# A change to a kernel

A Trainium2 kernel in Tile. Each change is traced through the code before it is run; then its result is given, and at the end why.

## The inputs

From the reference program:

~~~python
D_MODEL = 2048
BATCH = 1
SEQ = 256
DEPTH = 1
CHUNK = 64
Q_BLOCK = 128
D_PLE = 256
EPS = 1e-6
POOL_WIDTH = D_MODEL // 2
POOL_WINDOWS = (2, 4, 8, 16)
POOL_GROUPS = len(POOL_WINDOWS)
POOL_GROUP_WIDTH = POOL_WIDTH // POOL_GROUPS
V_HEAD = 128
MLA_HEADS = (D_MODEL // 2) // V_HEAD
MLA_WIDTH = MLA_HEADS * V_HEAD
QK_NOPE = 128
QK_ROPE = 64
QK_HEAD = QK_NOPE + QK_ROPE
Q_LORA = 512
KV_LORA = 512
ROPE_THETA = 10000.0
MIX_WIDTH = POOL_WIDTH + MLA_WIDTH
IN_COLS = POOL_WIDTH + Q_LORA + KV_LORA + QK_ROPE
PEER_HEADS = 8
PEER_NKEYS = 128
PEER_EXPERTS = PEER_NKEYS * PEER_NKEYS
PEER_DKEY = 256
PEER_HALF = PEER_DKEY // 2
PEER_TOPK = 16
PEER_TOK_BLOCK = 128
kernel_name = "hybrid_pool_mla_peer_ple"
_drawn_inputs = setup_inputs
def setup_inputs(seed: int = 0) -> dict:
    key = jax.random.key(seed)
    ks = jax.random.split(key, 24)
    f32 = jnp.float32
    def nrm(k, shape, scale):
        return jax.random.normal(k, shape, f32) * scale
    def gain(k, n):
        return 1.0 + 0.02 * jax.random.normal(k, (DEPTH, n), f32)
    x = jax.random.normal(ks[0], (BATCH, SEQ, D_MODEL), f32)
    p = jax.random.normal(ks[1], (DEPTH, BATCH, SEQ, D_PLE), f32)
    offs = jax.random.randint(ks[2], (BATCH, 1), 0, 4096, dtype=jnp.int32)
    positions = offs + jnp.arange(SEQ, dtype=jnp.int32)[None, :]
    return {
        "x": x,
        "p": p,
        "positions": positions,
        "mix_norm_gain": gain(ks[3], D_MODEL),
        "w_in": nrm(ks[4], (DEPTH, D_MODEL, IN_COLS), D_MODEL ** -0.5),
        "w_pool": nrm(ks[5], (DEPTH, POOL_GROUPS, POOL_GROUP_WIDTH, POOL_GROUP_WIDTH), POOL_GROUP_WIDTH ** -0.5),
        "pool_scale": 1.0 + 0.1 * jax.random.normal(ks[6], (DEPTH, POOL_WIDTH), f32),
        "q_lat_gain": gain(ks[7], Q_LORA),
        "kv_lat_gain": gain(ks[8], KV_LORA),
        "w_uq": nrm(ks[9], (DEPTH, Q_LORA, MLA_HEADS * QK_HEAD), Q_LORA ** -0.5),
        "w_ukv": nrm(ks[10], (DEPTH, KV_LORA, MLA_HEADS * (QK_NOPE + V_HEAD)), KV_LORA ** -0.5),
        "q_norm_gain": gain(ks[11], QK_HEAD),
        "k_norm_gain": gain(ks[12], QK_HEAD),
        "w_out": nrm(ks[13], (DEPTH, MIX_WIDTH, D_MODEL), MIX_WIDTH ** -0.5),
        "ffn_norm_gain": gain(ks[14], D_MODEL),
        "w_pq": nrm(ks[15], (DEPTH, D_MODEL, PEER_HEADS * PEER_DKEY), D_MODEL ** -0.5),
        "sub_k1": nrm(ks[16], (DEPTH, PEER_HEADS, PEER_NKEYS, PEER_HALF), PEER_HALF ** -0.5),
        "sub_k2": nrm(ks[17], (DEPTH, PEER_HEADS, PEER_NKEYS, PEER_HALF), PEER_HALF ** -0.5),
        "expert_u": nrm(ks[18], (DEPTH, PEER_EXPERTS, D_MODEL), D_MODEL ** -0.5),
        "expert_v": nrm(ks[19], (DEPTH, PEER_EXPERTS, D_MODEL), PEER_HEADS ** -0.5),
        "ple_norm_gain": gain(ks[20], D_MODEL),
        "w_ple_gate": nrm(ks[21], (DEPTH, D_MODEL, D_MODEL), D_MODEL ** -0.5),
        "w_ple_proj": nrm(ks[22], (DEPTH, D_PLE, D_MODEL), D_PLE ** -0.5),
    }
def setup_inputs(seed=0):
    import zlib
    import numpy as np
    out = dict(_drawn_inputs(seed))
    spreads = {}
    factors = {'mix_norm_gain': 3.13,
     'q_lat_gain': 8.0,
     'kv_lat_gain': 6.905,
     'q_norm_gain': 8.0,
     'k_norm_gain': 7.628,
     'ffn_norm_gain': 14.696,
     'ple_norm_gain': 64.0}
    for name, (base, spread) in spreads.items():
        noise = np.random.default_rng([zlib.crc32(name.encode()), seed]).standard_normal(out[name].shape)
        drawn = base * np.exp(spread * noise) if base else spread * noise
        out[name] = __import__('jax').numpy.asarray(drawn.astype(out[name].dtype))
    for name, factor in factors.items():
        out[name] = (out[name] * factor).astype(out[name].dtype)
    return out
~~~

## The kernel

This version passes the check below. Parts that the changes do not touch are left out, as marked.

~~~python
from collections import deque
import numpy as np
import concourse.bass as bass
import concourse.tile as tile
from concourse import mybir
F32 = mybir.dt.float32
F32R = mybir.dt.float32r
BF16 = mybir.dt.bfloat16
I32 = mybir.dt.int32
U32 = mybir.dt.uint32
AF = mybir.ActivationFunctionType
OP = mybir.AluOpType
AX = mybir.AxisListType
PSUM = bass.MemoryType.PSUM
DRAM = bass.MemoryType.DRAM
P = 128
T = 256
D = 2048
KT = D // P
EPS = 1e-6
NH = 8
NE = 128
TOPK = 16
NEG = -3.0e38
MASK = -1.0e30
CAPS = (33, 32, 32)
TILE0 = (0, CAPS[0], CAPS[0] + CAPS[1])
# ... lines 28 to 34 stand in the diff
    def __init__(self, nc, pool, units, loads=2, splits=2):
        self.nc, self.pool, self.units = nc, pool, units
        self.loads, self.splits = loads, splits
        self.raw = {}
        self.parts = [(u, i) for u, (_, cols, parts, _) in enumerate(units) for i in range(parts)]
        self.ready = deque()
        self.n_load = self.n_split = self.n_got = 0
        self.end = len(units)
    def load(self, upto):
        while self.n_load < min(upto + 1, self.end):
            src, cols, parts, by_part = self.units[self.n_load]
            if callable(src):
                self.raw[self.n_load] = src()
                self.n_load += 1
                continue
            raw = self.pool.tile([P, 2048], F32, name="raw", tag="raw")
            w = cols // parts
            if by_part:
                for i in range(parts):
                    self.nc.scalar.dma_start(raw[:, i * w:(i + 1) * w], src[:, i * w:(i + 1) * w])
            else:
                self.nc.sync.dma_start(raw[:, :cols], src)
            self.raw[self.n_load] = raw
            self.n_load += 1
    def split(self, upto):
        while self.n_split < min(upto + 1, len(self.parts)):
            u, i = self.parts[self.n_split]
            if u >= self.end:
                break
            self.load(u)
            _, cols, parts, _ = self.units[u]
            w = cols // parts
            r = self.raw[u][:, i * w:(i + 1) * w]
            hi = self.pool.tile([P, 1024], F32R, name="hi", tag="hi")
            lo = self.pool.tile([P, 1024], F32R, name="lo", tag="lo")
            self.nc.scalar.copy(hi[:, :w], r)
            self.nc.vector.tensor_tensor(lo[:, :w], r, hi[:, :w].bitcast(F32), op=OP.subtract)
            self.ready.append((hi[:, :w], lo[:, :w], w))
            self.n_split += 1
    def get(self):
        u, _ = self.parts[self.n_got]
        self.load(u + self.loads)
        self.split(self.n_got + self.splits)
        self.n_got += 1
        return self.ready.popleft()
def emit(tc, a):
    nc = tc.nc
    pe, act, dve, pool, sp = nc.tensor, nc.scalar, nc.vector, nc.gpsimd, nc.sync
    def f32(x):
        return x.bitcast(F32)
    def open_pool(**kw):
        cm = tc.tile_pool(bufs=1, **kw)
# ... lines 87 to 91 left out
    strm_cm = tc.tile_pool(name="stream", bufs=3)
    strm = strm_cm.__enter__()
    ps_cm = tc.tile_pool(name="ps", bufs=8, space=PSUM)
    psp = ps_cm.__enter__()
    dram_cm, dramp = open_pool(name="dram", space=DRAM)
    coefD = dramp.tile([ROWS + 1, T], F32, name="coefD")
    flag = const.tile([1, 1], I32, name="flag")
    s2_cm, s2 = open_pool(name="s2")
    def bank():
        return psp.tile([P, 512], F32, name="bank", tag="bank")
    units = []
    def unit(src, cols=2048, parts=2, by_part=False):
        units.append((src, cols, parts, by_part))
    for g in range(4):
        unit(a["w_in_q"][g], parts=4 if g == 0 else 2, by_part=g == 0)
    for c in range(2):
        for g in range(4):
            unit(a["w_in_kv"][c, g], 1152)
    for c in range(3):
        unit(a["w_uq"][c])
    for c in range(4):
        unit(a["w_ukv"][c])
    for c in range(2):
        for g in range(4):
            unit(a["w_in_p"][c, g])
    unit(a["w_pool"])
    for half in range(2):
        for n in range(4):
            for g in (2 * half, 2 * half + 1):
# ... lines 121 to 134 stand in the diff
        c = max(range(3), key=lambda c: (todo[c][1] - todo[c][0]) / total[c])
        order.append((c, todo[c][0]))
        todo[c][0] += 1
    order += [(2, CAPS[2] - 2), (2, CAPS[2] - 1)]
    for n in range(4):
        for g in range(4):
# ... lines 141 to 147 stand in the diff
            if side:
                side.popleft()()
    def flush():
        while side:
            side.popleft()()
    def mm3(ps, ah, al, bh, bl, start, stop):
        pe.matmul(ps, ah, bh, start=start, stop=False)
        pe.matmul(ps, ah, bl, start=False, stop=False)
        pe.matmul(ps, al, bh, start=False, stop=stop)
    def split_scaled(hi, lo, src, scale):
        act.activation(hi, src, AF.Copy, scale=scale)
        dve.scalar_tensor_tensor(lo, src, scale, f32(hi), op0=OP.mult, op1=OP.subtract)
    def split(hi, lo, src):
        act.copy(hi, src)
        dve.tensor_tensor(lo, src, f32(hi), op=OP.subtract)
    def evac_scaled(dst, ps, scale):
        act.activation(dst, ps, AF.Copy, scale=scale)
    def tok_mm(kts, n, lhs, psl, after=None, t_major=False):
        lh, ll = lhs
        kts = list(kts)
        i = 0
        part = 0
        while i < len(kts):
            wh, wl, w = feed.get()
# ... lines 172 to 174 left out
            order = [(j, t) for j in range(k) for t in range(2)]
            if t_major:
                order = [(j, t) for t in range(2) for j in range(k)]
            for j, t in order:
                kt = kts[i + j]
                ts = slice(t * P, (t + 1) * P)
                mm3(psl[t][:, :n], lh[:, kt, ts], ll[:, kt, ts], whv[:, j, :], wlv[:, j, :],
                    start=(i + j == 0), stop=(i + j == len(kts) - 1))
            i += k
            (after or hook)(*((part,) if after else ()))
            part += 1
    def feat_mm(bh, bl, ps, after):
        for i in range(2):
            wh, wl, _ = feed.get()
            whv = wh.rearrange("p (k n) -> p k n", n=P)
            wlv = wl.rearrange("p (k n) -> p k n", n=P)
            for j in range(8):
                kt = 8 * i + j
                mm3(ps[:, :T], whv[:, j, :], wlv[:, j, :], bh[:, kt, :], bl[:, kt, :],
                    start=(kt == 0), stop=(kt == KT - 1))
            if i == 0:
                after(0)
# ... lines 197 to 199 left out
    h = [fr.tile([P, D], F32, name=f"h{t}") for t in range(2)]
    f1_cm, f1 = open_pool(name="front1")
    gx = f1.tile([P, 64 + T], F32, name="gx", tag="qkr", bufs=2)
    sp.dma_start(gx, a["gains_x0"])
    warm = f1.tile([P, 512], F32, name="warm", tag="junk", bufs=2)[:, 0:8]
# ... lines 205 to 210 left out
    def load_x(g):
        xr = f1.tile([P, 4, T], F32, name="xr", tag="xr", bufs=2)
        if g == 0:
            sp.dma_start(xr[:, 1, :], a["xT"][:, 1, :])
            sp.dma_start(xr[:, 2:4, :], a["xT"][:, 2:4, :])
        else:
            sp.dma_start(xr, a["xT"][:, 4 * g:4 * g + 4, :])
        return xr
    def split_x(g, xr):
        for i in range(4):
            kt = 4 * g + i
            src = gx[:, 64:] if kt == 0 else xr[:, i, :]
            split_scaled(xH[:, kt, :], xL[:, kt, :], src, g_mix[:, kt:kt + 1])
    feed.load(0)
# ... lines 225 to 229 left out
    pool.affine_select(out=ident, in_=ident, compare_op=OP.not_equal, fill=1.0, base=0,
                       pattern=[[-1, P]], channel_multiplier=1)
    nhalf = const.tile([P, 8], F32, name="nhalf")
    pool.memset(nhalf, -0.5)
    def rsqrt_mean(dst, ss, n, tmp_pool):
        w = dst.shape[-1]
        v = tmp_pool.tile([P, 8], F32, name="rs_v", tag="rs_v", bufs=4)
        dve.tensor_scalar(v[:, :w], ss, 1.0 / n, EPS, op0=OP.mult, op1=OP.add)
        pool.tensor_tensor(dst, v[:, :w], nhalf[:, :w], op=OP.pow)
    zp = [f1.tile([P, 1024], F32, name=f"zp{t}", tag="zp", bufs=2) for t in range(2)]
# ... lines 240 to 243 left out
    def junk(n, dt=F32):
        return f1.tile([P, 512], F32, name="junk", tag="junk", bufs=2)[:, :n]
    def x_stats(t, q):
        act.activation(junk(512), h[t][:, 512 * q:512 * (q + 1)], AF.Square, accum_out=ssx[:, t, q:q + 1])
    psl = [bank(), bank()]
# ... lines 249 to 257 left out
    tok_mm(range(KT), 512, (xH, xL), psl, after=after_q)
    pos = f1.tile([P, 2], I32, name="pos")
    sp.dma_start(pos, a["pos"])
    invf = f1.tile([P, 32], F32, name="invf")
    sp.dma_start(invf, a["inv_freq"])
    qkg = f1.tile([P, 2, 64], F32, name="qkg")
    sp.dma_start(qkg, a["rope_gain"])
    qkn = f1.tile([P, 2], F32, name="qkn")
    sp.dma_start(qkn, a["nope_gain"])
    mrow = f1.tile([1, 2, P], BF16, name="mrow")
    pool.memset(mrow[:, 0, 0:64], 1.0)
    pool.memset(mrow[:, 0, 64:P], 0.0)
# ... lines 270 to 276 stand in the diff
    cL = s2.tile([P, 8, T], F32R, name="cL", tag="yL")
    ssl = f1.tile([P, 2, 2], F32, name="ssl")
    rl = f1.tile([P, 2, 2], F32, name="rl")
    sskr = f1.tile([P, 2], F32, name="sskr")
    zl = [f1.tile([P, 1024], F32, name=f"zl{t}", tag="xr", bufs=2) for t in range(2)]
    for t in range(2):
        act.copy(zl[t][:, 0:512], psl[t])
        sp.dma_start(h[t], a["x"][t * P:(t + 1) * P, :])
    def x_norm():
        for t in range(2):
            dve.tensor_reduce(ss1[:, t:t + 1], ssx[:, t, :], axis=AX.X, op=OP.add)
        rsqrt_mean(rstd1, ss1, D, f1)
# ... lines 289 to 291 left out
    def lat_norm(i):
        for _ in range(2):
            dve.tensor_tensor(ssl[:, :, i], ssl[:, :, i], rstd1, op=OP.mult)
        rsqrt_mean(rl[:, :, i], ssl[:, :, i], 512, f1)
        dve.tensor_tensor(rl[:, :, i], rl[:, :, i], rstd1, op=OP.mult)
    def lat_T(cb):
        pt = bank()
# ... lines 299 to 305 left out
    C2 = float(np.float32(np.round((2 * np.pi - C1) * 2 ** 21) / 2 ** 21))
    C3 = float(np.float32(2 * np.pi - C1 - C2))
    MAGIC = 12582912.0
    def tables(t):
# ... lines 310 to 312 left out
        dve.tensor_scalar(ang, invf, posf[:, t:t + 1], None, op0=OP.mult)
        n0 = f1.tile([P, 32], F32, name=f"n0{t}")
        dve.tensor_scalar(n0, ang, float(1.0 / (2 * np.pi)), MAGIC, op0=OP.mult, op1=OP.add)
        dve.tensor_scalar(n0, n0, MAGIC, None, op0=OP.subtract)
        for c in (C1, C2, C3):
            dve.scalar_tensor_tensor(ang, n0, -c, ang, op0=OP.mult, op1=OP.add)
# ... lines 319 to 321 left out
        dve.scalar_tensor_tensor(ang, ang, -1.0, ang, op0=OP.mult, op1=OP.max)
        dve.tensor_scalar(ang, ang, -1.0, float(np.pi / 2), op0=OP.mult, op1=OP.add)
        act.activation(sc[:, 0, :], ang, AF.Sin)
        sincos.append(sc)
    side.append(lambda: lat_stats(0))
    for cb in range(4):
        side.append(lambda cb=cb: lat_T(cb))
    side.append(lambda: tables(0))
    side.append(lambda: tables(1))
    for t in range(2):
        for q in (0, 2):
            side.append(lambda t=t, q=q: (x_stats(t, q), x_stats(t, q + 1)))
    side.append(x_norm)
    for c in range(2):
        psl = [bank(), bank()]
# ... lines 337 to 349 left out
        side.append(lambda cb=cb: lat_T(cb))
# ... lines 351 to 370 left out
    def rotary(dst, src, t, nh):
# ... lines 372 to 377 left out
        lo, hi = slice(0, 32), slice(32, 64)
# ... lines 379 to 409 left out
        side.extend([lambda t=t: q_stats(t, 0), lambda t=t: q_stats(t, 1), lambda t=t: q_norm(t),
                     lambda t=t: q_rot(t)])
# ... lines 412 to 417 left out
    def head_T(j, nope, which):
        dst, gcol, src, rsrc, rdst = ((qT, 0, q3s, qr, qrT), (kT, 1, kvs, kr, krT))[which]
# ... lines 420 to 432 left out
        side.extend([lambda t=t: k_stats(t, 0), lambda t=t: k_stats(t, 1), lambda t=t: k_norm(t),
                     lambda t=t: k_rot(t)])
# ... lines 435 to 445 left out
        dve.tensor_reduce(mx, s, axis=AX.X, op=OP.max)
# ... lines 447 to 483 left out
    def heads_out(j):
        po = bank()
        for i in range(2):
            hh = 2 * j + i
            pT = pTs.pop(i)
            v0, v1 = kvs[0][:, hh, 128:256], kvs[1][:, hh, 128:256]
# ... lines 490 to 506 left out
    for i in range(2):
        wh, wl, _ = feed.get()
        whv = wh.rearrange("p (g c d) -> p g c d", g=2, c=2)
        wlv = wl.rearrange("p (g c d) -> p g c d", g=2, c=2)
        for gg in range(2):
            for dt in range(2):
                pt = bank()
                for ct in range(2):
                    kb = 4 * i + 2 * gg + ct
                    ds = slice(dt * P, (dt + 1) * P)
# ... lines 517 to 520 left out
    def w_out_half(half, n, after=None):
# ... lines 522 to 539 left out
    iota = gt.tile([P, TOPK], F32, name="iota")
    pool.iota(iota, pattern=[[1, TOPK]], base=0, channel_multiplier=0,
              allow_small_or_imprecise_dtypes=True)
# ... lines 543 to 547 left out
    i2col = gt.tile([P, 1], F32, name="i2col")
    pool.iota(i2col, pattern=[[0, 1]], base=0, channel_multiplier=1, allow_small_or_imprecise_dtypes=True)
    iotab = gt.tile([P, P], BF16, name="iotab")
    pool.iota(iotab, pattern=[[1, P]], base=0, channel_multiplier=0,
              allow_small_or_imprecise_dtypes=True)
# ... lines 553 to 635 left out
    def lookup(t, half, h0):
        hs = slice(h0, h0 + 4)
        eq = sel.tile([P, 4 * TOPK, TOPK], F32, name="eq", tag="eq", bufs=1)
        sh = [P, 4 * TOPK, TOPK]
# ... lines 640 to 650 left out
        dve.tensor_reduce(sm, g, axis=AX.X, op=OP.add)
# ... lines 652 to 654 left out
    def slots_T(t):
# ... lines 656 to 658 left out
        ts = slice(t * P, (t + 1) * P)
# ... lines 660 to 689 left out
    for j in range(16):
        ps = bank()
# ... lines 692 to 698 left out
        qp = f2.tile([P, T], F32, name="qp", tag="qp", bufs=2)
# ... lines 700 to 709 left out
    st = {"tiles": 0, "groups": 0, "wk": None, "CB": None, "n_used": 0, "n_list": 0, "oh": deque(),
          "pace": 0.0, "vp": None, "asked": 0, "due": deque()}
    cms = {}
    onehots = {}
    def open_wk():
        close(sel_cm)
        cms["wk"], st["wk"] = open_pool(name="wk", side="right")
        cms["B"], pB = open_pool(name="actB", side="right")
        st["CB"] = pB.tile([P, 64, T], F32, name="CB")
    def pairs(x):
        return x.rearrange("p t (i c) -> p t i c", c=2)
    def group_hots(g):
        wk = st["wk"]
        onehots[g] = []
        sh = [P, 2, 64, 2]
        for u in range(2):
            tk = 4 * g + 2 * u
            oo = wk.tile([P, 4, 2, P], BF16, name="oo", tag="oo", bufs=3)
            m1 = wk.tile([P, 2, P], BF16, name="m1", tag="m1")
            cols = iotab.rearrange("p (i c) -> p i c", c=2)[:, None].to_broadcast(sh)
            dve.tensor_tensor(pairs(m1), cols, e1T[:, tk:tk + 2, None, :].to_broadcast(sh), op=OP.is_equal)
            dve.tensor_tensor(pairs(oo[:, 3]), cols, e2T[:, tk:tk + 2, None, :].to_broadcast(sh), op=OP.is_equal)
            for k in range(2):
                (pool if k else dve).tensor_tensor(pairs(oo[:, k]), pairs(m1),
                                                   gT[:, k, tk:tk + 2, None, :].to_broadcast(sh), op=OP.mult)
            for i in range(2):
                evac_scaled(oo[:, 2, i], m1[:, i], gT2[:, tk + i:tk + i + 1])
                onehots[g].append((oo[:, 3, i], [oo[:, k, i] for k in range(3)]))
    def group(g):
        pt = bank()
        for i, (o2, o1) in enumerate(onehots.pop(g)):
# ... lines 741 to 743 left out
        ts = slice(4 * g, 4 * g + 4)
        for C, base in ((CA, 0), (st["CB"], 64)):
            m = min(max(st["tiles"] - base, 0), 64)
            if m > 0:
                dve.tensor_tensor(C[:, 0:m, ts], pv[:, base:base + m, :], C[:, 0:m, ts], op=OP.mult)
            if m < 64:
                act.copy(C[:, m:64, ts], pv[:, base + m:base + 64, :])
        st["groups"] += 1
    def u_done(j, ps):
        C = CA if j < 64 else st["CB"]
        dst = C[:, j % 64, :]
        c = 4 * st["groups"]
        if c < T:
            act.activation(dst[:, c:], ps[:, c:T], AF.Gelu_apprx_tanh)
        if c > 0:
            tmp = st["wk"].tile([P, T], F32, name="gl", tag="gl")
# ... lines 760 to 778 stand in the diff
            apply_absolute_value=True))
        st["n_used"] = hi
    def open_vp():
        close(cms["A"])
        cms["V"], vp = open_pool(name="vp")
        st["vp"] = vp
        st["pr"] = vp.tile([P, 2 * T], F32, name="pr")
        sp.dma_start(st["pr"], a["pT"])
        vst["idx"] = [vp.tile([P, 2, NT], I32, name=f"idx{i}") for i in range(2)]
        ct = kept(512, "ct").bitcast(BF16)
        st["cb"] = ct[:, 0:3 * P].rearrange("p (c i) -> p c i", c=3)
        st["tot"] = ct[:, 3 * P:6 * P].rearrange("p (c i) -> p c i", c=3)
        st["ones"], st["tri"] = ct[:, 6 * P:7 * P], ct[:, 7 * P:8 * P]
        pool.memset(st["cb"], 0.0)
        pool.memset(st["ones"], 1.0)
# ... lines 794 to 800 stand in the diff
        m = st["used"][:, :, lo:hi]
        cf = ring([P, 2, P], F32, "cf")
        st["cf"] = [cf[:, 0, :w], m[:, 0], m[:, 1]]
        st["pos"] = cf[:, 1, :w]
        dve.tensor_scalar(m, m, 0.0, None, op0=OP.is_gt)
        dve.tensor_tensor(cf[:, 0, :w], m[:, 0], m[:, 1], op=OP.mult)
        dve.tensor_tensor(m, m, cf[:, 0:1, :w].to_broadcast([P, 2, w]), op=OP.subtract)
        dve.tensor_copy(st["cb"][:, 0, lo:hi], cf[:, 0, :w])
        dve.tensor_copy(st["cb"][:, 1:3, lo:hi], m)
    def totals(s):
        tt = bank()
        for c in range(3):
            pe.matmul(tt[:, c * P:(c + 1) * P], st["cb"][:, c], st["ones"], start=True, stop=True)
        act.copy(st["tot"].rearrange("p a b -> p (a b)"), tt[:, :3 * P])
    def ranks(s):
        lo, hi = STAGES[s:s + 2]
        st["rank"] = bank()
        for c in range(3):
            r = st["rank"][:, c * P:c * P + hi - lo]
            pe.matmul(r, st["tri"], st["cb"][:, c, lo:hi], start=True, stop=False)
            pe.matmul(r, st["tot"][:, c], st["tri"][:, lo:hi], start=False, stop=True)
    def places(s):
        lo, hi = STAGES[s:s + 2]
        w = hi - lo
        pos = st["pos"]
        okt = ring([P, 2, P], F32, "ok")
        ok, tmp = okt[:, 0, :w], okt[:, 1, :w]
        for c in range(3):
            r = st["rank"][:, c * P:c * P + w]
            cf = st["cf"][c]
            dve.scalar_tensor_tensor(ok, r, CAPS[c] * P - 0.5, cf, op0=OP.is_lt, op1=OP.mult)
            if c == 1 and s == len(STAGES) - 2:
                dve.scalar_tensor_tensor(ok, r, EARLY * P - 0.5, ok, op0=OP.is_gt, op1=OP.mult)
            dve.tensor_tensor(cf, cf, ok, op=OP.subtract)
            dve.scalar_tensor_tensor(tmp if c else pos, r, TILE0[c] * P + 1.0, ok, op0=OP.add, op1=OP.mult)
            if c:
                dve.tensor_tensor(pos, pos, tmp, op=OP.add)
        dve.tensor_scalar(pos, pos, -1.0, None, op0=OP.add)
    def places2(s):
        lo, hi = STAGES[s:s + 2]
        w = hi - lo
        lt = ring([P, 2, P], I32, "lhi")
        lhi = lt[:, :, :w]
# ... lines 844 to 896 stand in the diff
        dve.tensor_copy(vst["idx"][i], rows)
    def set_flag():
        dve.tensor_reduce(over[:, 3:4], over[:, 0:3], axis=AX.X, op=OP.max)
# ... lines 900 to 917 stand in the diff
        vst["n"] += 1
        pool.indirect_dma_start(out=raw, out_offset=None, in_=a["V"],
# ... lines 920 to 925 stand in the diff
        while st["pace"] >= 1.0:
            hook()
            st["pace"] -= 1.0
    for j in range(NE):
        ps = bank()
        if j == 0:
            def after_u0(part):
                key_scores(15)
# ... lines 934 to 936 left out
            CA = pA.tile([P, 64, T], F32, name="CA")
            for t in range(2):
                side.append(lambda t=t: decode(t))
                for half in range(2):
                    for h0 in (0, 4):
                        side.append(lambda t=t, half=half, h0=h0: lookup(t, half, h0))
                side.append(lambda t=t: gates(t))
                side.append(lambda t=t: slots_T(t))
            side.append(open_wk)
            side.append(lambda: group_hots(0))
            for g in range(64):
                side.append(lambda g=g: group(g))
                if g + 1 < 64:
                    side.append(lambda g=g: group_hots(g + 1))
        else:
            feat_mm(xnH, xnL, ps, u_hook)
        u_done(j, ps)
        if st["groups"] == 64:
            while st["asked"] < 120 and st["asked"] + 8 <= j + 1:
                for b in range(2):
                    side.append(lambda lo=st["asked"], b=b: used(lo, lo + 8, b))
                st["asked"] += 8
                if st["asked"] in STAGES:
                    st["due"].append(STAGES.index(st["asked"]) - 1)
            if j % 2 == 0 and spans[0][1] + 2 <= st["tiles"]:
                write_coefs(sp)
            if st["vp"] is None and spans[0][0] >= 64 and st["n_used"] >= 64:
# ... lines 964 to 980 stand in the diff
    pL = vp.tile([P, 2, T], F32R, name="pL")
    split(pH.rearrange("p a b -> p (a b)"), pL.rearrange("p a b -> p (a b)"), st["pr"])
    def proj(n):
        psl = [bank(), bank()]
# ... lines 985 to 1018 stand in the diff
        h2 = [pl.tile([P, D], F32, name=f"h2{t}") for t in range(2)]
# ... lines 1020 to 1048 stand in the diff
            feed.load(held + 1)
    def tail(acc, pl, h2, filler):
        sse = pl.tile([P, 2, 4], F32, name="sse")
        ss3 = pl.tile([P, 2], F32, name="ss3")
        rstd3 = pl.tile([P, 2], F32, name="rstd3")
        gH = s2.tile([P, KT, T], F32R, name="gH", tag="yH")
        gL = s2.tile([P, KT, T], F32R, name="gL", tag="yL")
        def add_values(n):
            for t in range(2):
                hs = h2[t][:, 512 * n:512 * (n + 1)]
                dve.tensor_tensor(hs, acc[t][n], hs, op=OP.add)
        def h2_stats(n):
            for t in range(2):
                jk = pl.tile([P, 512], F32, name="junk3", tag="junk3", bufs=2)
                act.activation(jk, h2[t][:, 512 * n:512 * (n + 1)], AF.Square, accum_out=sse[:, t, n:n + 1])
        def h2_T(n):
            for half in range(2):
                pt = bank()
# ... lines 1067 to 1073 left out
        def rstd():
            for t in range(2):
                dve.tensor_reduce(ss3[:, t:t + 1], sse[:, t, :], axis=AX.X, op=OP.add)
            rsqrt_mean(rstd3, ss3, D, pl)
# ... lines 1078 to 1084 left out
        for n in range(4):
            psl = [bank(), bank()]
            tok_mm(range(KT), 512, (gH, gL), psl, t_major=n == 3,
                   after=(lambda part: steps[part]()) if n == 0 else None)
            for t in range(2):
                for q in range(2 if n == 3 else 1):
                    w = 256 if n == 3 else 512
                    o = pl.tile([P, 512], F32, name="o", tag="o", bufs=4)[:, :w]
                    cs = slice(512 * n + w * q, 512 * n + w * (q + 1))
                    act.activation(o, psl[t][:, w * q:w * (q + 1)], AF.Sigmoid, scale=rstd3[:, t:t + 1])
                    dve.tensor_tensor(o, o, pp[t][:, cs], op=OP.mult)
                    dve.tensor_tensor(o, o, h2[t][:, cs], op=OP.add)
                    (sp if n == 3 and t == 1 and q == 1 else act).dma_start(a["out"][t * P:(t + 1) * P, cs], o)
    tail(acc, pl, h2, lambda: proj(3))
    close(e_cm)
    def all_values():
        fb_cm, fb = open_pool(name="fb", side="right")
        zero = fb.tile([P, 512], F32R, name="zero")
        wide = fb.tile([P, 512], F32, name="wide")
        pool.memset(wide, 0.0)
        act.copy(zero, wide)
        acc = [[bank() for _ in range(4)] for _ in range(2)]
        for t in range(2):
# ... lines 1108 to 1129 stand in the diff
        return fb_cm, fb, acc
    n_over = nc.values_load(flag, min_val=0, max_val=1 << 20)
    with tc.If(n_over > 0):
        fb_cm, fb, acc = all_values()
        h2 = load_h2(fb)
        again = []
        for n in range(4):
            for g in range(4):
                again.append((a["w_gate"][n, g], 2048, 2, False))
        feed.units, feed.parts = again, [(u, i) for u in range(16) for i in range(2)]
        feed.n_load = feed.n_split = feed.n_got = 0
        feed.raw = {}
        feed.end = len(again)
        tail(acc, fb, h2, lambda: None)
        close(fb_cm)
    close(cms["V"], cms["wk"], gt_cm, s2_cm, dram_cm, ps_cm, strm_cm, const_cm)
def _pool_matrix():
    m = np.zeros((4, T, T), np.float64)
    for g, w in enumerate(WINDOWS):
# ... lines 1149 to 1152 left out
    return np.ascontiguousarray(m.reshape(4, 2, P, T).transpose(2, 1, 0, 3), dtype=np.float32)
def _layout(inp):
# ... lines 1155 to 1159 left out
    def tok_units(w, n):
        k, m = w.shape
        return c(w.reshape(k // 512, 4, P, m // n, n).transpose(3, 0, 2, 1, 4).reshape(m // n, k // 512, P, 4 * n))
    d = {
# ... lines 1164 to 1167 left out
        "gains_x0": c(np.concatenate([
            col(i["mix_norm_gain"][0], 16), col(i["ffn_norm_gain"][0], 16), col(i["ple_norm_gain"][0], 16),
            col(i["q_lat_gain"][0], 4), col(i["kv_lat_gain"][0], 4), col(i["pool_scale"][0], 8), x.T[0:P]], axis=1)),
        "rope_gain": c(np.broadcast_to(np.stack([i["q_norm_gain"][0, 128:], i["k_norm_gain"][0, 128:]])[None],
                                       (P, 2, 64))),
        "nope_gain": c(np.stack([i["q_norm_gain"][0, :128], i["k_norm_gain"][0, :128]], axis=1)),
# ... lines 1174 to 1186 left out
        "U": c(i["expert_u"][0].reshape(NE, P, KT, P).transpose(0, 3, 2, 1).reshape(NE, P, 2048)),
# ... lines 1188 to 1192 left out
def kernel(**inputs):
# ... lines 1194 to 1198 left out
    for name, v in arrays.items():
        aps[name] = nc.dram_tensor(f"in_{name}", v.shape, mybir.dt.from_np(v.dtype), kind="ExternalInput").ap()
# ... lines 1201 to 1206 left out
~~~

## The check

Each version is built for the chip and then run in the instruction-level simulator with its race detector on. The run must end, and the outputs must be finite and agree with the reference within bounds. A version can fail by a data race, a semaphore race, a deadlock, NaN or inf, wrong values, a read of memory that it has not written, or a refusal by the build. The simulator fills memory that was never written with NaN and refuses most reads of bytes that still belong to an earlier tile. Tile gives a tile its slot at its first write; tiles of one tag take their slots in the order in which the code first writes them, while other ready work may be reordered; a deadlock over slots is found when the kernel is built.

## Change 1, to the kernel above

~~~diff
--- before.py
+++ after.py
@@ -28,7 +28,11 @@
 NT = sum(CAPS)
 ROWS = NE * P
 STAGES = (0, 96, 120, 128)
-EARLY = 6
+N0 = STAGES[1]
+EARLY = 14
+BETWEEN = 10
+START = 117
+NL = NT + NT % 2
 WINDOWS = (2, 4, 8, 16)
 ROPE_THETA = 10000.0
 class Feed:
@@ -121,14 +125,16 @@
                 unit(a["w_out"][n, g])
     for j in range(16):
         unit(a["w_pq"][j])
+    vst = {"n": 0}
+    order = [(1, i) for i in range(EARLY)]
     for j in range(NE):
         unit(a["U"][j])
+        if START <= j < START + BETWEEN:
+            unit(lambda t=order[j - START]: vst["load"](*t))
     for n in range(4):
         if n == 3:
             held = len(units)
         unit(a["w_proj"][n], 1024, 1)
-    vst = {"n": 0}
-    order = [(1, i) for i in range(EARLY)]
     todo = [[0, CAPS[0]], [EARLY, CAPS[1]], [0, CAPS[2] - 2]]
     total = [n - k for k, n in todo]
     while any(k < n for k, n in todo):
@@ -141,7 +147,7 @@
             unit(a["w_gate"][n, g])
     feed = Feed(nc, strm, units)
     feed.end = held
-    feed_v = Feed(nc, strm, [(lambda c=c, i=i: vst["load"](c, i), D, 2, False) for c, i in order], loads=3)
+    feed_v = Feed(nc, strm, [(lambda c=c, i=i: vst["load"](c, i), D, 2, False) for c, i in order[BETWEEN:]], loads=3)
     side = deque()
     def hook(n=1):
         for _ in range(n):
@@ -270,7 +276,7 @@
     pool.memset(mrow[:, 1, :], MASK)
     zrow = f1.tile([P, 512], F32, name="zrow", tag="junk", bufs=2)[0:1, :T]
     pool.memset(zrow, 0.0)
-    sp.dma_start(coefD[ROWS:ROWS + 1, :], zrow)
+    sp.dma_start(coefD[0:1, :], zrow)
     PT = f1.tile([P, 2, 4, T], F32, name="PT")
     sp.dma_start(PT, a["pool_mat"])
     cH = s2.tile([P, 8, T], F32R, name="cH", tag="yH")
@@ -760,19 +766,25 @@
             act.activation(tmp[:, :c], ps[:, :c], AF.Gelu_apprx_tanh)
             dve.tensor_tensor(dst[:, :c], tmp[:, :c], dst[:, :c], op=OP.mult)
         st["tiles"] += 1
-    coef_rows = coefD[0:ROWS, :].rearrange("(p i) t -> p i t", i=NE)
+    coef_rows = (coefD[1:1 + P * N0, :].rearrange("(p i) t -> p i t", i=N0),
+                 coefD[1 + P * N0:, :].rearrange("(p i) t -> p i t", i=NE - N0))
     spans = deque([(8 * i, 8 * i + 8) for i in range(15)] + [(120, 124), (124, 126), (126, 127), (127, 128)])
     def write_coefs(eng):
         lo, hi = spans.popleft()
         C, b = (CA, 0) if lo < 64 else (st["CB"], 64)
-        eng.dma_start(coef_rows[:, lo:hi, :], C[:, lo - b:hi - b, :])
+        rows, r = (coef_rows[0], 0) if lo < N0 else (coef_rows[1], N0)
+        eng.dma_start(rows[:, lo - r:hi - r, :], C[:, lo - b:hi - b, :])
     def kept(n, name):
         return st["wk"].tile([P, n], F32, name=name, tag="oo", bufs=3)
     def ring(shape, dt, name):
-        return st["vp"].tile(shape, dt, name=name, tag="lt", bufs=6)
+        return st["vp"].tile(shape, dt, name=name, tag="lt", bufs=3)
     def used(lo, hi, b):
         if "used" not in st:
-            st["used"] = kept(512, "used")[:, 0:2 * P].rearrange("p (b i) -> p b i", b=2)
+            ut = kept(512, "used")
+            st["used"] = ut[:, 0:2 * P].rearrange("p (b i) -> p b i", b=2)
+            st["k1"] = ut[:, 2 * P:3 * P].bitcast(BF16).rearrange("p (k c) -> p k c", c=2)
+            pool.iota(st["k1"], pattern=[[1, P], [0, 2]], base=1, channel_multiplier=0,
+                      allow_small_or_imprecise_dtypes=True)
         C, o = (CA, 0) if lo < 64 else (st["CB"], 64)
         tc.keep_in_program_order(dve.tensor_reduce(
             st["used"][:, b, lo:hi], C[:, lo - o:hi - o, b * P:(b + 1) * P], axis=AX.X, op=OP.max,
@@ -794,7 +806,9 @@
         pool.memset(st["tri"], 1.0)
         pool.affine_select(out=st["tri"], in_=st["tri"], compare_op=OP.is_gt, fill=0.0, base=0,
                            pattern=[[1, P]], channel_multiplier=-1)
-        st["lf"] = kept(512, "lf")[:, 0:2 * NT]
+        lt = kept(512, "lf")
+        st["lf"] = lt[:, 0:2 * NL].rearrange("p (a n) -> p a n", a=2)
+        st["lohi"] = lt[:, 2 * NL:2 * NL + 2 * P].bitcast(BF16).rearrange("p (a i c) -> p a i c", a=2, c=2)
     def classes(s):
         lo, hi = STAGES[s:s + 2]
         w = hi - lo
@@ -844,53 +858,55 @@
         dve.tensor_copy(lhi[:, 1], st["pos"])
         dve.tensor_single_scalar(lhi[:, 0], lhi[:, 1], P - 1, op=OP.bitwise_and)
         dve.tensor_single_scalar(lhi[:, 1], lhi[:, 1], 7, op=OP.arith_shift_right)
-        st["lohi"] = ring([P, 2, P], F32, "lohi")
-        dve.tensor_copy(st["lohi"][:, :, :w], lhi)
+        dve.tensor_copy(st["lohi"][:, :, :w], lhi[:, :, :, None].to_broadcast([P, 2, w, 2]))
         st["list"] = bank()
     def places3(s):
         cf = st["cf"]
         dve.tensor_tensor(cf[1], cf[1], cf[2], op=OP.add)
         dve.tensor_tensor(cf[1], cf[1], cf[0], op=OP.add)
         dve.tensor_reduce(over[:, s:s + 1], cf[1], axis=AX.X, op=OP.max)
-    def column(s, k):
+    def columns(s, k):
+        into_list(s)
         j = k - STAGES[s]
         lohi = st["lohi"]
-        oh = ring([P, P + 2 * NT], BF16, "oh")
-        (dve if s == 2 and j % 2 else pool).tensor_scalar(oh[:, 0:P], iotab, lohi[:, 0, j:j + 1], None,
-                                                          op0=OP.is_equal)
-        dve.tensor_scalar(oh[:, P:P + NT], iotab[:, :NT], lohi[:, 1, j:j + 1], float(k + 1),
-                          op0=OP.is_equal, op1=OP.mult)
-        dve.tensor_scalar(oh[:, P + NT:], iotab[:, :NT], lohi[:, 1, j:j + 1], i2col,
-                          op0=OP.is_equal, op1=OP.mult)
-        st["oh"].append(oh)
+        def among(a, n):
+            sh = [P, 4, n // 2, 2]
+            return (iotab[:, :n].rearrange("p (i c) -> p i c", c=2)[:, None].to_broadcast(sh),
+                    a[:, :, None, :].to_broadcast(sh))
+        ol = ring([P, 4, P], BF16, "ol")
+        oh = st["vp"].tile([P, 2, 4, NL], BF16, name="oh", tag="oh", bufs=2)
+        dve.tensor_tensor(pairs(ol), *among(lohi[:, 0, j:j + 4], P), op=OP.is_equal)
+        dve.tensor_tensor(pairs(oh[:, 0]), *among(lohi[:, 1, j:j + 4], NL), op=OP.is_equal)
+        dve.tensor_scalar(oh[:, 1], oh[:, 0], i2col, None, op0=OP.mult)
+        dve.tensor_tensor(pairs(oh[:, 0]), pairs(oh[:, 0]),
+                          st["k1"][:, k:k + 4, None, :].to_broadcast([P, 4, NL // 2, 2]), op=OP.mult)
+        for i in range(4):
+            st["oh"].append((ol[:, i], oh[:, :, i]))
     def into_list(s):
+        out = st["list"][:, :2 * NL].rearrange("p (a n) -> p a n", a=2)
         while st["oh"]:
-            oh = st["oh"].popleft()
+            ol, oh = st["oh"].popleft()
             k = st["n_list"]
-            pe.matmul(st["list"][:, :2 * NT], oh[:, 0:P], oh[:, P:], start=(k == STAGES[s]),
-                      stop=(k == STAGES[s + 1] - 1))
+            pe.matmul(out, ol, oh, start=(k == STAGES[s]), stop=(k == STAGES[s + 1] - 1))
             st["n_list"] += 1
-    def columns(s, k0, n):
-        into_list(s)
-        for k in range(k0, min(k0 + n, STAGES[s + 1])):
-            column(s, k)
     def list_end(s):
         into_list(s)
+        out = st["list"][:, :2 * NL].rearrange("p (a n) -> p a n", a=2)
         if s == 0:
-            dve.tensor_copy(st["lf"], st["list"][:, :2 * NT])
+            dve.tensor_copy(st["lf"], out)
         else:
-            dve.tensor_tensor(st["lf"], st["list"][:, :2 * NT], st["lf"], op=OP.add)
+            dve.tensor_tensor(st["lf"], out, st["lf"], op=OP.add)
     def indices(i):
-        lf = st["lf"].rearrange("p (a n) -> p a n", a=2)
-        v1, i2 = lf[:, 0], lf[:, 1]
+        v1, i2 = st["lf"][:, 0, :NT], st["lf"][:, 1, :NT]
         rows = ring([P, 2, NT], F32, "rows")
         rv, rc = rows[:, 0], rows[:, 1]
-        free = ring([P, NT], F32, "free")
+        late = ring([P, NT], F32, "late")
         dve.scalar_tensor_tensor(rv, v1, float(P), i2, op0=OP.mult, op1=OP.add)
         dve.tensor_scalar(rv, rv, -float(P), 0.0, op0=OP.add, op1=OP.max)
-        dve.scalar_tensor_tensor(rc, i2, float(NE), v1, op0=OP.mult, op1=OP.add)
-        dve.tensor_scalar(free, v1, 0.0, ROWS + 1.0, op0=OP.is_equal, op1=OP.mult)
-        dve.scalar_tensor_tensor(rc, rc, -1.0, free, op0=OP.add, op1=OP.add)
+        dve.tensor_scalar(late, i2, float(NE - 2 * N0), float((P - 1) * N0), op0=OP.mult, op1=OP.add)
+        dve.scalar_tensor_tensor(late, v1, N0 + 0.5, late, op0=OP.is_gt, op1=OP.mult)
+        dve.scalar_tensor_tensor(rc, i2, float(N0), v1, op0=OP.mult, op1=OP.add)
+        dve.tensor_tensor(rc, rc, late, op=OP.add)
         for c in (1, 2):
             seg = rc[:, TILE0[c]:TILE0[c] + CAPS[c]]
             dve.tensor_scalar(seg, seg, 2.0, c - 1.0, op0=OP.mult, op1=OP.add)
@@ -900,18 +916,18 @@
         pt = bank()
         pe.matmul(pt[0:1, 0:1], over[:, 3:4], over[:, 3:4], start=True, stop=True)
         dve.tensor_copy(flag, pt[0:1, 0:1])
-    def stage_tasks(s, n):
+    def stage_tasks(s):
         lo, hi = STAGES[s:s + 2]
         out = [lambda f=f: f(s) for f in (classes, totals, ranks, places, places2, places3)]
-        for k in range(lo, hi, n):
-            out.append(lambda k=k: columns(s, k, n))
+        for k in range(lo, hi, 4):
+            out.append(lambda k=k: columns(s, k))
         out.append(lambda: list_end(s))
         return out
     def row(c, i, which):
         n = TILE0[c] + i
         return vst["idx"][0 if c == 1 and i < EARLY else 1][:, which, n:n + 1]
     def load_v(c, i):
-        if vst["n"] < 3 or vst["n"] % 2:
+        if vst["n"] < BETWEEN + 3 or vst["n"] % 2:
             raw = st["vp"].tile([P, D], F32, name="vraw", tag="vraw", bufs=3)
         else:
             raw = strm.tile([P, D], F32, name="raw", tag="raw")
@@ -920,6 +936,48 @@
                                 in_offset=bass.IndirectOffsetOnAxis(ap=row(c, i, 0), axis=0))
         return raw
     vst["load"] = load_v
+    half_rows = coefD.rearrange("r (b t) -> (r b) t", b=2)
+    def coef_load(c, i):
+        w = T if c == 0 else P
+        cr = st["vp"].tile([P, T], F32, name="cr", tag="cr", bufs=4)
+        src = coefD if c == 0 else half_rows
+        if c == 1 and i < EARLY:
+            src = src[0:2 * (1 + P * N0), :]
+        pool.indirect_dma_start(out=cr[:, :w], out_offset=None, in_=src,
+                                in_offset=bass.IndirectOffsetOnAxis(ap=row(c, i, 1), axis=0))
+        return cr[:, :w]
+    def coef_split(cr):
+        w = cr.shape[-1]
+        ch = st["vp"].tile([P, T], F32R, name="ccH", tag="ccH", bufs=3)
+        cl = st["vp"].tile([P, T], F32R, name="ccL", tag="ccL", bufs=3)
+        split(ch[:, :w], cl[:, :w], cr)
+        return ch, cl
+    crs, ccs, acc = deque(), deque(), [None, None]
+    turns = [[j for j, (c, _) in enumerate(order) if c in (0, t + 1)] for t in range(2)]
+    def first_coefs():
+        while spans[0][0] < STAGES[1]:
+            write_coefs(sp)
+        crs.extend(coef_load(*order[n]) for n in range(3))
+    def v_tile(n, f, after=lambda i: None):
+        c = order[n][0]
+        if n + 3 < NT:
+            crs.append(coef_load(*order[n + 3]))
+        if n == 0:
+            ccs.append(coef_split(crs.popleft()))
+        if crs:
+            ccs.append(coef_split(crs.popleft()))
+        ch, cl = ccs.popleft()
+        for i in range(2):
+            vh, vl, _ = f.get()
+            for t in ((0, 1) if c == 0 else (c - 1,)):
+                if acc[t] is None:
+                    acc[t] = [bank() for _ in range(4)]
+                ts = slice(t * P, (t + 1) * P) if c == 0 else slice(0, P)
+                for q in range(2):
+                    ns = slice(512 * q, 512 * (q + 1))
+                    mm3(acc[t][2 * i + q], ch[:, ts], cl[:, ts], vh[:, ns], vl[:, ns],
+                        start=(n == turns[t][0]), stop=(n == turns[t][-1]))
+            after(i)
     CA = None
     def u_hook(*_):
         st["pace"] += 1.75 if st["wk"] and st["groups"] < 64 else 1.0
@@ -964,17 +1022,18 @@
                 open_vp()
             if st["vp"] is not None and st["due"]:
                 s = st["due"].popleft()
-                side.extend(stage_tasks(s, 3))
-                if s == 1:
-                    side.extend([lambda: indices(0), lambda: feed_v.load(2)])
+                side.extend(stage_tasks(s))
+                if s == 0:
+                    side.extend([lambda: indices(0), first_coefs])
         if j == NE - 2:
-            for b in range(2):
-                side.append(lambda b=b: used(120, 127, b))
+            side.extendleft(lambda b=b: used(120, 127, b) for b in range(2))
         u_hook()
+        if START <= j < START + BETWEEN:
+            v_tile(j - START, feed, lambda i: u_hook())
     print("left", len(side), spans)
     flush()
     while spans:
-        write_coefs(act)
+        write_coefs(sp)
     vp = st["vp"]
     pp = [vp.tile([P, D], F32, name=f"pp{t}") for t in range(2)]
     pH = vp.tile([P, 2, T], F32R, name="pH")
@@ -985,34 +1044,25 @@
         tok_mm(range(2), 512, (pH, pL), psl)
         for t in range(2):
             act.copy(pp[t][:, 512 * n:512 * (n + 1)], psl[t])
-    half_rows = coefD.rearrange("r (b t) -> (r b) t", b=2)
-    def coef_load(c, i):
-        w = T if c == 0 else P
-        cr = vp.tile([P, T], F32, name="cr", tag="cr", bufs=4)
-        pool.indirect_dma_start(out=cr[:, :w], out_offset=None, in_=coefD if c == 0 else half_rows,
-                                in_offset=bass.IndirectOffsetOnAxis(ap=row(c, i, 1), axis=0))
-        return cr[:, :w]
-    def coef_split(cr):
-        w = cr.shape[-1]
-        ch = vp.tile([P, T], F32R, name="ccH", tag="ccH", bufs=3)
-        cl = vp.tile([P, T], F32R, name="ccL", tag="ccL", bufs=3)
-        split(ch[:, :w], cl[:, :w], cr)
-        return ch, cl
     s = len(STAGES) - 2
-    crs = deque(coef_load(*order[i]) for i in range(3))
+    feed_v.load(2)
     proj(0)
-    for b in range(2):
-        used(127, 128, b)
-    classes(s)
-    totals(s)
+    with tc.high_priority():
+        for b in range(2):
+            used(127, 128, b)
+        classes(s)
+        totals(s)
     proj(1)
-    ranks(s)
-    places(s)
-    places2(s)
+    with tc.high_priority():
+        ranks(s)
+        places(s)
+        places2(s)
+    feed_v.split(0)
     proj(2)
-    ccs = deque([coef_split(crs.popleft())])
-    columns(s, 120, 4)
-    last_steps = deque([lambda: columns(s, 124, 4), lambda: list_end(s), lambda: (indices(1), places3(s)), set_flag])
+    with tc.high_priority():
+        columns(s, 120)
+    last_steps = deque([lambda: columns(s, 124), lambda: list_end(s), lambda: indices(1),
+                        lambda: (places3(s), set_flag())])
     close(cms["B"])
     e_cm, pl = open_pool(name="ple", side="right")
     def load_h2(pl):
@@ -1020,29 +1070,12 @@
         for t in range(2):
             sp.dma_start(h2[t], hd[t])
         return h2
-    acc = [None, None]
-    turns = [[j for j, (c, _) in enumerate(order) if c in (0, t + 1)] for t in range(2)]
-    for j, (c, _) in enumerate(order):
+    for j in range(BETWEEN, NT):
         if last_steps:
-            last_steps.popleft()()
-        if j + 3 < NT:
-            crs.append(coef_load(*order[j + 3]))
-        if crs:
-            ccs.append(coef_split(crs.popleft()))
-        ch, cl = ccs.popleft()
-        for i in range(2):
-            vh, vl, _ = feed_v.get()
-            if j == NT - 1:
-                feed.split(feed.n_got + i)
-            for t in ((0, 1) if c == 0 else (c - 1,)):
-                if acc[t] is None:
-                    acc[t] = [bank() for _ in range(4)]
-                ts = slice(t * P, (t + 1) * P) if c == 0 else slice(0, P)
-                for n in range(2):
-                    ns = slice(512 * n, 512 * (n + 1))
-                    mm3(acc[t][2 * i + n], ch[:, ts], cl[:, ts], vh[:, ns], vl[:, ns],
-                        start=(j == turns[t][0]), stop=(j == turns[t][-1]))
-        if j == 8:
+            with tc.high_priority():
+                last_steps.popleft()()
+        v_tile(j, feed_v, (lambda i: feed.split(feed.n_got + i)) if j == NT - 1 else lambda i: None)
+        if j == EARLY + 4:
             h2 = load_h2(pl)
         elif j == NT - 6:
             feed.end = len(units)
@@ -1108,22 +1141,23 @@
             for n in range(4):
                 pe.matmul(acc[t][n], zero[:, :P], zero, start=True, stop=False)
         Vt = a["V"].rearrange("(i p) d -> i p d", p=P)
-        with tc.For_i(0, NE, 1) as j:
-            raw = fb.tile([P, D], F32, name="fraw")
-            sp.dma_start(raw, Vt[bass.ds(j, 1)].rearrange("i p d -> p (i d)"))
-            cr = fb.tile([P, T], F32, name="fcr")
-            sp.dma_start(cr, coef_rows[:, bass.ds(j, 1), :].rearrange("p i t -> p (i t)"))
-            vh = fb.tile([P, D], F32R, name="fvh")
-            vl = fb.tile([P, D], F32R, name="fvl")
-            split(vh, vl, raw)
-            ch = fb.tile([P, T], F32R, name="fch")
-            cl = fb.tile([P, T], F32R, name="fcl")
-            split(ch, cl, cr)
-            for t in range(2):
-                ts = slice(t * P, (t + 1) * P)
-                for n in range(4):
-                    ns = slice(512 * n, 512 * (n + 1))
-                    mm3(acc[t][n], ch[:, ts], cl[:, ts], vh[:, ns], vl[:, ns], start=False, stop=False)
+        for rows, i0 in ((coef_rows[0], 0), (coef_rows[1], N0)):
+            with tc.For_i(0, rows.shape[1], 1) as j:
+                raw = fb.tile([P, D], F32, name="fraw")
+                sp.dma_start(raw, Vt[bass.ds(j + i0, 1)].rearrange("i p d -> p (i d)"))
+                cr = fb.tile([P, T], F32, name="fcr")
+                sp.dma_start(cr, rows[:, bass.ds(j, 1), :].rearrange("p i t -> p (i t)"))
+                vh = fb.tile([P, D], F32R, name="fvh")
+                vl = fb.tile([P, D], F32R, name="fvl")
+                split(vh, vl, raw)
+                ch = fb.tile([P, T], F32R, name="fch")
+                cl = fb.tile([P, T], F32R, name="fcl")
+                split(ch, cl, cr)
+                for t in range(2):
+                    ts = slice(t * P, (t + 1) * P)
+                    for n in range(4):
+                        ns = slice(512 * n, 512 * (n + 1))
+                        mm3(acc[t][n], ch[:, ts], cl[:, ts], vh[:, ns], vl[:, ns], start=False, stop=False)
         for t in range(2):
             for n in range(4):
                 pe.matmul(acc[t][n], zero[:, :P], zero, start=False, stop=True)
~~~

### Trace

1. The hunks in order.
 - Constants: `N0 = 96`, `EARLY` 6→14, `BETWEEN = 10`, `START = 117`, `NL = 98`.
 - Units: ten callable V units go into `feed` after U[117] to U[126]. `order` moves up, and `feed_v` takes `order[10:]`.
 - The zero row of `coefD` moves to row 0. `coef_rows` becomes two DRAM regions, and `write_coefs` picks one.
 - Tag "lt" goes from 6 to 3 slots. `k1` sits in the `used` tile and `lohi` in the `lf` tile.
 - `column` and `columns` become a four-wide `columns`, with a new tag "oh" (2 slots). `into_list`, `list_end` and `indices` are rewritten.
 - `stage_tasks`, `coef_load`, `coef_split` and the new `v_tile` come earlier in the code. `indices(0)` now follows stage 0.
 - The tail uses `high_priority`, re-cuts `last_steps` and starts its loop at `BETWEEN`. `all_values` loops over two regions.

2. Row formula. A write puts expert (p, k) with k < 96 at row 1 + 96p + k. With v1 = k+1 and i2 = p, `rc = i2*96 + v1` gives the same row. For k ≥ 96 the row is 1 + 12288 + 32p + k − 96. `late` adds 127·96 − 64p, so the sum is 96p + k + 1 + 12192 − 64p = 32p + k + 12193, which is the same value. An empty slot has v1 = i2 = 0 and gives row 0, the zero row. For classes 1 and 2 the doubling gives half-row 0 or 1 of that row, also zero. The arithmetic closes.

3. Kept tiles, 512 F32 each. `lf` holds 2·98 + 256 = 452 words. `used` holds 256 + 128 = 384. The bf16 views have 512 elements for (2,128,2) and 256 for (128,2). `k1` is written by `pool.iota` at the first `used` and read later by `columns`. `lohi` is written in `places2` before `columns`. Values to 128 are exact in bf16, and position −1 shifts to −1, which matches no column. Each byte range has a writer first.

4. New operands. `pairs(ol)` is [P,4,64,2], and `among` broadcasts iota from [P,1,64,2] and `lohi` from [P,4,1,2], the form `group_hots` uses. For `oh`, 98/2 = 49 pairs. The matmul takes `ol[:, i]` as [P,128] and `oh[:, :, i]` as [P,2,98], so the output has 196 F32 words, inside the 512 F32 of a bank that the Trainium skill's PSUM page sets. DVE writes SBUF only. The shapes agree.

5. Could three "lt" slots lock up? In the last stage `cf` lives until `places3`, which follows two `ol` tiles, `rows` and `late`. `ok` ends with `places` and `lhi` with `places2`. Two slots then serve `ol` and `ol`, and after `into_list` they serve `rows` and `late`, with `cf` in the third. The old code also kept `cf` past more than six later tiles of the tag, so slots come free in any order. Three is tight but enough.

6. PSUM banks. `acc[0]` takes four banks at j = 117, since order[0..13] are all class 1. Four remain for U, `rank`, `list`, totals and `proj`. `acc[1]` takes the other four at `order[14]` (its first tile in class 0 or 2). `list_end` is emitted at j = 11 and the bank in `set_flag` at j = 13, both before that tile. No cycle shows.

7. Stage 1 exclusion. `places` drops early ranks only for s = 2, while `idx[0]` is now made after stage 0. A stage 1 class-1 expert with rank under 14·128 = 1792 would be missed. With caps of 32·128 = 4096 per class and 96 of 128 columns in stage 0, the count is likely past 1792, but the inputs decide it. This remains a doubt about data only.

8. Who writes the index tiles before each read? `vst["idx"] = [vp.tile([P, 2, NT], I32, ...) for i in range(2)]` allocates them, and the only printed writer is `dve.tensor_copy(vst["idx"][i], rows)` in `indices(i)`. `row` picks `0 if c == 1 and i < EARLY else 1`. So order[0..12] and order[13] = (1,13) use `idx[0]`. `order[14]` comes from the `todo` loop: all three fractions are 1, `max` takes c = 0, so it is (0,0) and uses `idx[1]`. Had c been 1, i would be 14, also `idx[1]`.

9. When is `indices(1)` emitted? `last_steps` is [columns(124), list_end, indices(1), places3 with set_flag], one popped per trip of `for j in range(BETWEEN, NT)`.
 - j = 10: columns(124); then `v_tile(10)` loads coefficients of order[13], from `idx[0]`.
 - j = 11: `list_end`; then `v_tile(11)` runs `crs.append(coef_load(*order[n + 3]))` with n + 3 = 14, which uses `row(0, 0, 1)`, a column of `idx[1]`.
 - j = 12: `indices(1)` writes `idx[1]` for the first time.
 The read stands one trip before the write in program order.

10. Does the V load repeat it? `feed_v` unit 0 is order[10], with `loads=3`. At j = 10, `self.load(u + self.loads)` reaches unit 3, order[13]. At j = 11, u = 1 loads unit 4 = order[14], and `load_v` passes `row(0, 0, 0)` of `idx[1]`. Both gathers at j = 11 use it unwritten; within `v_tile` the `coef_load` call comes first.

11. Could priority rescue it? `tc.high_priority()` wraps only the popped step, and `indices(1)` is traced after these gathers, so a recorded dependence can only put its write behind the reads. No printed memset covers `idx[1]`. In the old code six early tiles remained when the loop began: order[6] was loaded at j = 3, while `indices(1)` ran at j = 2. Now only 14 − 10 = 4 early tiles remain, and the first late load is at BETWEEN + 1 with `indices(1)` at BETWEEN + 2.

12. Remaining places. `all_values` offsets V by `i0` per region, in step with the formula. The early gather is bounded to rows 0..12288, which covers `idx[0]` values. Whether `indices(0)` is queued before `feed` calls the first V unit depends on the pace of `side`, which the printed lines do not let one count.

13. Forecast: the gathers for order[14] at j = 11 take their offsets from `idx[1]`, a tile not yet written, on every schedule. That ranks above the data-dependent doubt of step 7. The expected first failure is a read of unwritten memory. A build-time refusal over the unwritten tile is the lesser alternative.

Verdict before the run: it reads memory that it has not written, or goes out of bounds (chance of passing: 4 in 100).

### Result

The version read memory that it had not written, or went out of bounds.

~~~text
RuntimeError: Attempt to read data for sbuf tensor idx1_11063 (id: 1318) accessed memory that's potentially conflicting with
  - CA_3820 (line 995, 
~~~

## Trying a fix

Step 9 found it: the message, cut after "line 995", names `idx1` unwritten over `CA`'s bytes. Merging `list_end` and `indices(1)` at j = 11 writes it before either gather, keeping `EARLY`. Step 7's slip, stage 1 ranks missing from `idx[0]`, needs the early guard from stage 1.

~~~diff
--- before.py
+++ after.py
@@ -844,5 +844,5 @@
             cf = st["cf"][c]
             dve.scalar_tensor_tensor(ok, r, CAPS[c] * P - 0.5, cf, op0=OP.is_lt, op1=OP.mult)
-            if c == 1 and s == len(STAGES) - 2:
+            if c == 1 and s > 0:
                 dve.scalar_tensor_tensor(ok, r, EARLY * P - 0.5, ok, op0=OP.is_gt, op1=OP.mult)
             dve.tensor_tensor(cf, cf, ok, op=OP.subtract)
@@ -1062,5 +1062,5 @@
     with tc.high_priority():
         columns(s, 120)
-    last_steps = deque([lambda: columns(s, 124), lambda: list_end(s), lambda: indices(1),
+    last_steps = deque([lambda: columns(s, 124), lambda: (list_end(s), indices(1)),
                         lambda: (places3(s), set_flag())])
     close(cms["B"])
~~~

At j = 11 the popped step now writes `idx[1]` before `v_tile(11)` gathers order[14] twice, so Tile can order both reads behind the write. The sequence of "lt" tiles is unchanged, and `list` and the flag's bank still come before `acc[1]`. The wider guard sends early ranks of stage 1 to `all_values`, which then has to be right. The larger risk is a fault later in the tail or in timing that the stopped run hid. Chance of passing: 77 in 100.

The patched version passed the check.

The run confirms that writing `idx[1]` at j = 11, ahead of both gathers, cures the read; the patched version was not run on a chip. It gives up the trip between `list_end` and `indices(1)`, and sets the flag one trip earlier. `EARLY = 15`, not run, would be another fix, since the first late gather would then fall at j = 12, behind the `indices(1)` that the unpatched list pops on that trip. The guard `s > 0` was not tested alone, so it is not proven.

## Why change 1 failed

The deciding rule, that most reads of bytes still belonging to an earlier tile are refused, is the checker's. Before the change, the early tiles outlasted the steps that finish the list.

A run on a chip would be harmed too (none was made): the gathers would use stale bits, such as those `CA` left, as row numbers, and the Trainium skill's page on debugging hangs names an invalid address as the likely cause of an aborted DMA.

The trace in hindsight. Step 9 decided it, with step 8 naming the tile and step 10 the second gather; step 11 rightly found that priority cannot move the write ahead. Step 1 is wrong that `stage_tasks` comes earlier in the code: it loses an argument where it stands, and of the old functions it names there only `coef_load` and `coef_split` move up. Step 7's cap of 4096 per class is loose, since `CAPS` gives class 0 33 tiles, but it holds for the class 1 that the step is about. The counts hold on recounting: row 32p + k + 12193 for the second region, 452 and 384 words in the kept tiles, 196 output words in a bank, 14·128 = 1792.

Step 7 called its doubt one about data only, yet the code could close it: with the wider guard an early rank of stage 1 stays in `cf`, reaches `over` and leads to `all_values`. The run does not show whether the check's inputs hold such a rank. Step 12's doubt about the pace of `side` is unchanged in the patched version, which passed, so `indices(0)` came in time; that order is fixed when the kernel is built, not by the inputs. Step 5's slots are also unchanged; of step 6's places only `set_flag` moved, to j = 12, still before `acc[1]`.

To carry over. When a change moves a loop's start or the count of items served by an early table, recount the trip at which the prefetch first reaches the late table, and compare it with the trip that writes that table.
